# A change to a kernel

A Trainium2 kernel in Tile. Each change is traced through the code before it is run; then its result is given, and at the end why.

## The inputs

From the reference program:

~~~python
D_MODEL = 1024
BATCH = 1
SEQ = 512
DEPTH = 2
CTX_LEN = 256
GRID_W = 64
N_BRANCH = 3
NA_HEADS = 8
NA_DH = 64
NA_KH = 8
NA_KW = 16
MLA_HEADS = 8
MLA_NOPE = 64
MLA_ROPE = 32
MLA_V = 64
MLA_Q_RANK = 384
MLA_KV_RANK = 256
MLA_QBLOCK = 128
LRU_W = 512
LRU_BLOCKS = 8
LRU_BS = LRU_W // LRU_BLOCKS
LRU_C = 8.0
CONV_W = 4
D_FF = 4 * D_MODEL
ROPE_BASE = 10000.0
EPS = 1e-6
NEG = -1e30
NA_WIDTH = NA_HEADS * NA_DH
MLA_WIDTH = MLA_HEADS * MLA_V
MLA_QK = MLA_NOPE + MLA_ROPE
SPLITS = (NA_WIDTH, NA_WIDTH, NA_WIDTH, MLA_Q_RANK, MLA_KV_RANK, MLA_ROPE, LRU_W, LRU_W, N_BRANCH * D_MODEL)
IN_COLS = sum(SPLITS)
kernel_name = "hybrid_na_mla_rglru_prefix_block"
~~~

The reference program's inputs, by name, type and shape:

~~~text
x: float32 [1, 512, 1024]
c: float32 [1, 1024]
ctx: float32 [1, 256, 1024]
c_ctx: float32 [1024]
w_mod: float32 [2, 1024, 6144]
b_mod: float32 [2, 6144]
g_mix: float32 [2, 1024]
g_mlp: float32 [2, 1024]
w_in: float32 [2, 1024, 6304]
na_q_gain: float32 [2, 64]
na_k_gain: float32 [2, 64]
na_rpb: float32 [2, 8, 15, 31]
mla_qa_gain: float32 [2, 384]
w_q_b: float32 [2, 384, 768]
mla_kva_gain: float32 [2, 256]
w_kv_b: float32 [2, 256, 1024]
mla_q_gain: float32 [2, 96]
mla_k_gain: float32 [2, 96]
lru_conv_w: float32 [2, 4, 512]
lru_conv_b: float32 [2, 512]
lru_wa: float32 [2, 2, 8, 64, 64]
lru_ba: float32 [2, 2, 512]
lru_wx: float32 [2, 2, 8, 64, 64]
lru_bx: float32 [2, 2, 512]
lru_lambda: float32 [2, 2, 512]
w_na_o: float32 [2, 512, 1024]
w_mla_o: float32 [2, 512, 1024]
w_lru_o: float32 [2, 512, 1024]
w_o: float32 [2, 1024, 1024]
w_ff1: float32 [2, 1024, 4096]
w_ff2: float32 [2, 4096, 1024]
~~~

## The kernel

This version passes the check below. Parts that the changes do not touch are left out, as marked.

~~~python
import math
from contextlib import ExitStack
import numpy as np
import concourse.bacc as _bacc
import concourse.bass as bass
import concourse.tile as tile
from concourse import mybir
from concourse._compat import with_exitstack
from concourse.bass_utils import run_bass_kernel_spmd
F32 = mybir.dt.float32
F32R = mybir.dt.float32r
BF16 = mybir.dt.bfloat16
I32 = mybir.dt.int32
AF = mybir.ActivationFunctionType
ALU = mybir.AluOpType
AX = mybir.AxisListType.X
D = 1024
LAT = 512
CTX = 256
TOK = LAT + CTX
ROWS = 8
COLS = 64
H = 8
KT = 8
LW = 512
EPS = 1e-6
NEG = -1e30
S_NQ, S_NK, S_NV, S_MQ, S_MKV, S_LU, S_LG, S_G = 0, 512, 1024, 1536, 1920, 2208, 2720, 3232
V_GMIX, V_GMLP, V_BMOD, V_CW, V_CB, V_BA, V_BX, V_LAM = 0, 8, 16, 64, 80, 84, 92, 100
V_QA, V_KVA, V_NAQ, V_NAK, V_MQN, V_MKN = 108, 111, 113, 114, 115, 116
NV = 117
NPG = 46
NRAW = 2
ROPE_PERM = np.concatenate([np.arange(0, 8), np.arange(16, 24), np.arange(8, 16), np.arange(24, 32)])
def _cut(w, c0, m):
    k = w.shape[0]
    return w[:, c0:c0 + m].reshape(k // 128, 128, m).transpose(1, 0, 2)
def _page_shape(key):
    kind = key[0]
    if kind in ("in", "o", "ff1", "ff2", "lru"):
        return 8, 128
    if kind == "tok":
        return key[5], key[3]
    if kind == "qb":
        return key[4], 384
    if kind == "kvb":
        return 2, 512
    if kind == "br":
        return 8, 128
    raise KeyError(kind)
def _page_data(key, a):
    kind, i = key[0], key[1]
    if kind == "in":
        return _cut(a["w_in"][i], key[2], 128)
    if kind == "tok":
        w = _cut(a["w_in"][i], key[2], key[3])[:, key[4]:key[4] + key[5]]
        if key[2] == S_MKV:
            w = np.concatenate([w[:, :, :256], w[:, :, 256:][:, :, ROPE_PERM]], axis=2)
        return w
    if kind == "qb":
        w = a["w_q_b"][i].reshape(384, H, 96)
        w = np.concatenate([w[:, :, :64], w[:, :, 64:][:, :, ROPE_PERM]], axis=2)
        w = w[:, 4 * key[2]:4 * key[2] + 4].reshape(384, 384)
        return _cut(w, 0, 384)[:, key[3]:key[3] + key[4]]
    if kind == "kvb":
        w = a["w_kv_b"][i].reshape(256, H, 128)[:, 4 * key[2]:4 * key[2] + 4]
        w = np.concatenate([w[:, :, :64].reshape(256, 256), w[:, :, 64:].reshape(256, 256)], axis=1)
        return _cut(w, 0, 512)
# ... lines 69 to 86 left out
def _all_keys(depth):
    keys = []
    for i in range(depth):
        for c0, n in ((S_LU, 4), (S_LG, 4), (S_G, 24)):
            keys += [("in", i, c0 + 128 * j) for j in range(n)]
        for half in range(2):
            for base in (S_NK, S_NQ, S_NV):
                keys += [("tok", i, base + 256 * half, 256, 4 * p, 4) for p in range(2)]
            keys += [("qb", i, half, 0, 2), ("qb", i, half, 2, 1), ("kvb", i, half)]
        keys += [("tok", i, S_MQ, 384, 2 * p, 2) for p in range(4)]
        keys += [("tok", i, S_MKV, 288, k0, n) for k0, n in ((0, 3), (3, 3), (6, 2))]
# ... lines 98 to 103 left out
def _offsets(depth):
    off, at = {}, 0
    for k in _all_keys(depth):
        a, b = _page_shape(k)
        off[k] = at
        at += 128 * a * b
    return off, at
def _na_key_tiles(n):
    return {0: [0, 1], 1: [0, 1, 2], 2: [1, 2, 3], 3: [2, 3]}[n]
def _bias_layout():
    col = {}
    at = 0
    for n in range(4):
        col[n] = at
        at += 128 * len(_na_key_tiles(n))
    return col, at
@with_exitstack
def kernel_body(ctx: ExitStack, tc: tile.TileContext, A: dict, order: list, record: bool, tap=None):
# ... lines 122 to 124 left out
    woff, _ = _offsets(depth)
    act, dve, pool, pe = nc.scalar, nc.vector, nc.gpsimd, nc.tensor
    if tap is None:
        tap = lambda *a: None
    LA, LOOK = 4, 1
    mark = getattr(tap, "mark", lambda *a: None)
    cst = ctx.enter_context(tc.tile_pool(name="cst", bufs=1))
    sml = ctx.enter_context(tc.tile_pool(name="sml", bufs=2))
    wp = ctx.enter_context(tc.tile_pool(name="wp", bufs=1))
    tp = ctx.enter_context(tc.tile_pool(name="tp", bufs=1))
    psp = ctx.enter_context(tc.tile_pool(name="psp", bufs=1, space=bass.MemoryType.PSUM))
    drp = ctx.enter_context(tc.tile_pool(name="drp", bufs=1, space=bass.MemoryType.DRAM))
    cnt = [0]
    def nm(s):
        cnt[0] += 1
        return f"{s}_{cnt[0]}"
    def pg(name, dt=F32):
        return tp.tile([128, TOK], dt, tag="t", bufs=NPG, name=nm(name))
    def ld(name):
        return tp.tile([128, TOK], F32, tag="ld", bufs=4, name=nm(name))
    def dps(name):
        return psp.tile([128, 1024], F32, tag="D", bufs=2, name=nm(name))
    def aps(name):
        return psp.tile([128, 512], F32, tag="A", bufs=4, name=nm(name))
    def small(name, shape, dt=F32, bufs=2):
        return sml.tile(shape, dt, tag=name, bufs=bufs, name=nm(name))
    class Stream:
        def __init__(self):
            self.nraw = self.nsp = self.nget = 0
            self.mode = "PD"
            self.raw, self.hl = {}, {}
        def load(self, j):
            while self.nraw <= j and self.nraw < len(order):
                k = order[self.nraw]
                a, b = _page_shape(k)
                t = wp.tile([128, 1024], F32, tag="wr", bufs=NRAW, name=nm("wr"))[:, :a * b]
                nc.sync.dma_start(t, A["wst"][woff[k]:woff[k] + 128 * a * b].rearrange("(p n) -> p n", p=128))
                self.raw[self.nraw] = t
                self.nraw += 1
        def split(self, j):
            while self.nsp <= j and self.nsp < len(order):
                self.load(self.nsp)
                t = self.raw.pop(self.nsp)
                a, b = _page_shape(order[self.nsp])
                hi = wp.tile([128, 1024], F32R, tag="wh", bufs=8, name=nm("wh"))[:, :a * b]
                lo = wp.tile([128, 1024], F32R, tag="wh", bufs=8, name=nm("wl"))[:, :a * b]
                mode = self.mode if self.mode != "alt" else ("AP", "PD")[self.nsp % 2]
                if mode[0] == "A":
                    act.activation(hi, t, AF.Copy)
                else:
                    pool.tensor_scalar(hi, t, 1.0, 0.0, op0=ALU.mult, op1=ALU.add)
                if mode[1] == "D":
                    dve.tensor_tensor(out=lo, in0=t, in1=hi, op=ALU.subtract)
                else:
                    pool.tensor_tensor(out=lo, in0=t, in1=hi, op=ALU.subtract)
                self.hl[self.nsp] = (hi.rearrange("p (a b) -> p a b", a=a), lo.rearrange("p (a b) -> p a b", a=a))
                self.nsp += 1
        def get(self, key):
            if record:
                order.append(key)
            assert order[self.nget] == key, (order[self.nget], key)
            self.split(self.nget)
            self.nget += 1
            return self.hl.pop(self.nget - 1)
        def ahead(self):
            if not record:
                self.split(self.nget + LOOK)
                self.load(self.nget + LOOK + 1)
    W = Stream()
    class Background:
        def __init__(self):
            self.q = []
            self.rate = 1.0
            self.credit = 0.0
        def add(self, g, front=False):
            self.q.insert(0, g) if front else self.q.append(g)
            return g
        def step(self):
            self.credit += self.rate
            while self.credit >= 1:
                self.credit -= 1
                while self.q:
                    if next(self.q[0], self) is self:
                        self.q.pop(0)
                    else:
                        break
        def finish(self, g):
            while g in self.q:
                for _ in self.q[0]:
                    pass
                self.q.pop(0)
            for _ in g:
                pass
    bg = Background()
    ident = cst.tile([128, 128], F32, name="ident")
    ones_f = cst.tile([128, 128], F32, name="ones_f")
    dve.memset(ones_f, 1.0)
    ones = cst.tile([128, 128], F32R, name="ones")
    dve.tensor_copy(ones, ones_f)
    junk = cst.tile([128, TOK], BF16, name="junk")
    junk_a = cst.tile([128, 384], BF16, name="junk_a")
    rope = cst.tile([128, 2, 4, 32], F32, name="rope")
    vec = [cst.tile([128, NV], F32, name=f"vec{i}") for i in range(depth)]
    rep = [cst.tile([128, 64], F32, name=f"rep{i}") for i in range(depth)]
    mods = [cst.tile([128, 2, 48], F32, name=f"mods{i}") for i in range(depth)]
    cT = cst.tile([128, 8, 2], F32, name="cT")
    th_d = [drp.tile([24, 128, TOK], F32, name=f"th_d{i}") for i in range(depth)]
    o_d = [drp.tile([8, 128, TOK], F32, name=f"o_d{i}") for i in range(depth)]
    x_d = drp.tile([8, 128, LAT], F32, name="x_d")
    def spread_c():
        sB[:] = [pg("sB") for _ in range(3)]
        for s in range(2):
            ps = dps("sB")
            for j in range(KT):
                pe.matmul(ps[:, 128 * j:128 * j + 128], sT[:, j, s:s + 1].to_broadcast([128, 128]), ident, start=True, stop=True)
            act.activation(sB[s], ps[:, :768], AF.Copy)
            act.activation(sB[2][:, 256 * s:256 * s + 256], ps[:, 768:], AF.Copy)
    wscp = []
    def load_sc(n):
        for _ in range(n):
            j = len(wscp)
            c = min(768, 8192 - 768 * j)
            t = pg("wsc")
            nc.sync.dma_start(t[:, :c], A["wsc"][:, 768 * j:768 * j + c])
            wscp.append(t)
    nc.sync.dma_start(cT, A["cT"])
    nc.sync.dma_start(ident, A["ident"])
    nc.sync.dma_start(vec[0], A["vec"][0])
    x = []
    for k in range(KT):
        t = pg("x")
        nc.sync.dma_start(t, A["x"][k])
        x.append(t)
    del t
    sT = cst.tile([128, 8, 2], F32, name="sT")
    act.activation(sT, cT, AF.Sigmoid)
    dve.tensor_tensor(out=sT, in0=sT, in1=cT, op=ALU.mult)
# ... lines 262 to 286 left out
    def mods_gen(i):
        for g in range(5 if i == 0 else 0, 16):
            yield from mod_group(i, g, (0, 1) if i < depth - 1 or g < 6 else (0,))
    mbg = Background()
    def split_sb(src, hi, lo):
        act.activation(hi, src, AF.Copy)
        dve.tensor_tensor(out=lo, in0=src, in1=hi, op=ALU.subtract)
    def split_ps(ps, hi, lo, scale=None, late=None):
        if scale is None:
            act.activation(hi, ps, AF.Copy)
        else:
            act.activation(hi, ps, AF.Copy, scale=scale)
        def low():
            if scale is None:
                dve.tensor_tensor(out=lo, in0=ps, in1=hi, op=ALU.subtract)
            else:
                dve.scalar_tensor_tensor(out=lo, in0=ps, scalar=scale, in1=hi, op0=ALU.mult, op1=ALU.subtract)
        low() if late is None else late.append(low)
    def rsqrt_small(y, ss, n, mul):
        v = small("rs_v", [128, 24])[:, :n]
        t = small("rs_t", [128, 24])[:, :n]
        dve.tensor_scalar(v, ss, mul, EPS, op0=ALU.mult, op1=ALU.add)
        yi = y.bitcast(I32)
        dve.tensor_scalar(yi, v.bitcast(I32), 1, None, op0=ALU.arith_shift_right)
        dve.tensor_scalar(yi, yi, -1, 0x5F3759DF, op0=ALU.mult, op1=ALU.add)
        dve.tensor_scalar(v, v, -0.5, None, op0=ALU.mult)
        for _ in range(3):
            dve.tensor_tensor(out=t, in0=y, in1=y, op=ALU.mult)
            dve.tensor_tensor(out=t, in0=t, in1=v, op=ALU.mult)
            dve.scalar_tensor_tensor(out=y, in0=t, scalar=1.5, in1=y, op0=ALU.add, op1=ALU.mult)
    def bc(ap, n):
        return ap.rearrange("p (t o) -> p t o", o=1).to_broadcast([128, ap.shape[1], n])
    def segs(n):
        return ((0, 512), (512, n)) if n > 512 else ((0, n),)
    def mm_T(ps, wh, wl, hi, lo, sg, kts, at=None):
        for k in range(kts):
            for wt, mv in ((wh, hi), (wh, lo), (wl, hi)):
                for a, b in sg:
                    pe.matmul(ps[:, a:b], wt[:, k, :], mv[k][:, a:b], start=k == 0 and wt is wh and mv is hi,
                              stop=k == kts - 1 and wt is wl)
            if k == at:
                W.ahead()
            bg.step()
            mbg.step()
    def T_tile(key, hi, lo, sg, name):
        wh, wl = W.get(key)
        ps = dps(name)
        mm_T(ps, wh, wl, hi, lo, sg, KT, at=0)
        return ps
    class Norm:
        def __init__(self, i, xs, gcol, sccol, shcol, groups):
            self.i, self.xs, self.groups, self.shcol = i, xs, groups, shcol
            self.cols = (gcol, sccol)
            self.ss = [None] * len(groups)
            self.H, self.L, self.G, self.R, self.sq = [None] * KT, [None] * KT, {}, {}, {}
        def stat(self, k, g, spread=False):
            _, a, b = self.groups[g]
            n = b - a
            sq, hi, lo = pg("sq"), pg("sqh", F32R), pg("sql", F32R)
            act.activation(sq[:, :n], self.xs[k][:, a:b], AF.Square)
            if spread:
                pool.tensor_scalar(hi[:, :n], sq[:, :n], 1.0, 0.0, op0=ALU.mult, op1=ALU.add)
                dve.tensor_tensor(out=lo[:, :n], in0=sq[:, :n], in1=hi[:, :n], op=ALU.subtract)
            else:
                split_sb(sq[:, :n], hi[:, :n], lo[:, :n])
            self.sq[k, g] = (hi, lo)
        def sum(self, k, g):
            _, a, b = self.groups[g]
            n = b - a
            if k == 0:
                self.ss[g] = aps("ss")
            hi, lo = self.sq.pop((k, g))
            for mv in (hi, lo):
                pe.matmul(self.ss[g][:, :n], ones, mv[:, :n], start=k == 0 and mv is hi, stop=k == KT - 1 and mv is lo)
        def rstd(self, g):
# ... lines 362 to 370 left out
            self.R[g] = pg("R")
            pool.tensor_tensor(out=self.R[g][:, :n].rearrange("p (t n) -> p t n", n=128),
                               in0=ident.rearrange("p (t n) -> p t n", t=1).to_broadcast([128, nt, 128]),
                               in1=bc(y, 128), op=ALU.mult)
        def spread(self, g):
            _, a, b = self.groups[g]
            n = b - a
            ps = aps("R")
            pe.matmul(ps[:, :n], ones_f, self.R[g][:, :n], start=True, stop=True)
            act.activation(self.R[g][:, :n], ps[:, :n], AF.Copy)
        def gain(self, g, k0=0, k1=8):
            i, s = self.i, self.groups[g][0]
            if g not in self.G:
                self.G[g] = small("G", [128, 8], bufs=4)
            dve.scalar_tensor_tensor(out=self.G[g][:, k0:k1], in0=mods[i][:, s, self.cols[1] + k0:self.cols[1] + k1], scalar=1.0,
                                     in1=vec[i][:, self.cols[0] + k0:self.cols[0] + k1], op0=ALU.add, op1=ALU.mult)
        def scale_x(self, k, g, eng=dve):
            s, a, b = self.groups[g]
            t = pg("xn")
            eng.tensor_tensor(out=t[:, :b - a], in0=self.xs[k][:, a:b], in1=self.R[g][:, :b - a], op=ALU.mult)
            return t
        def shift(self, k, g, t):
            i = self.i
            s, a, b = self.groups[g]
            pool.tensor_scalar(t[:, :b - a], t[:, :b - a], self.G[g][:, k:k + 1],
                               mods[i][:, s, self.shcol + k:self.shcol + k + 1], op0=ALU.mult, op1=ALU.add)
            if self.H[k] is None:
                self.H[k], self.L[k] = pg("h", F32R), pg("l", F32R)
        def split(self, k, g, t):
            s, a, b = self.groups[g]
            split_sb(t[:, :b - a], self.H[k][:, a:b], self.L[k][:, a:b])
# ... lines 402 to 418 left out
    def proj_tok(keys_, hi, lo, toks, N):
# ... lines 420 to 426 left out
        for key in keys_:
            wh, wl = W.get(key)
            nk = _page_shape(key)[0]
            for k in range(nk):
                for t in range(toks):
                    c = slice(128 * t, 128 * t + 128)
                    o = ds_[t][:, :N]
                    pe.matmul(o, hi[kk][:, c], wh[:, k, :], start=kk == 0, stop=False)
                    pe.matmul(o, hi[kk][:, c], wl[:, k, :], start=False, stop=False)
                    pe.matmul(o, lo[kk][:, c], wh[:, k, :], start=False, stop=kk == total - 1)
                kk += 1
                if k == 0:
# ... lines 439 to 442 left out
    def norm_tail(nr, g, wait):
        yield
        nr.sum(6, g)
        yield
        nr.sum(7, g)
        yield from nr.finish(g, wait)
    bias_col, bias_w = _bias_layout()
    class Softmax:
        def __init__(self, S, sg, P, bias):
            self.S, self.sg, self.P, self.bias = S, sg, P, bias
            self.l2, self.nmx = small("l2", [128, 2], bufs=6), small("nmx", [128, 1], bufs=6)
        def maxima(self):
            if self.bias is not None:
                (c0, w0), (c1, w1) = self.sg
                m2 = small("m2", [128, 2], bufs=6)
                dve.tensor_tensor_reduce(out=self.P[:, :w0], in0=self.S[:, c0:c0 + w0], in1=self.bias, scale=1.0, scalar=-3.0e38,
                                         op0=ALU.add, op1=ALU.max, accum_out=m2[:, 0:1])
                dve.reduce_max(m2[:, 1:2], self.S[:, c1:c1 + w1], axis=AX)
                dve.tensor_scalar(self.nmx, m2[:, 0:1], m2[:, 1:2], -1.0, op0=ALU.max, op1=ALU.mult)
            else:
                (c0, w), = self.sg
                dve.reduce_max(self.nmx, self.S[:, c0:c0 + w], axis=AX, negate=True)
        def exp(self):
            if self.bias is not None:
                (c0, w0), (c1, w1) = self.sg
                act.activation(self.P[:, :w0], self.P[:, :w0], AF.Exp, bias=self.nmx, accum_out=self.l2[:, 0:1])
                act.activation(self.P[:, w0:w0 + w1], self.S[:, c1:c1 + w1], AF.Exp, bias=self.nmx, accum_out=self.l2[:, 1:2])
            else:
                (c0, w), = self.sg
                act.activation(self.P[:, :w], self.S[:, c0:c0 + w], AF.Exp, bias=self.nmx, accum_out=self.l2[:, 0:1])
        def scale(self):
            w = sum(n for _, n in self.sg)
            if self.bias is not None:
                dve.tensor_tensor(out=self.l2[:, 0:1], in0=self.l2[:, 0:1], in1=self.l2[:, 1:2], op=ALU.add)
            rl = small("rl", [128, 1], bufs=6)
            dve.reciprocal(rl, self.l2[:, 0:1])
            pool.tensor_scalar(self.P[:, :w], self.P[:, :w], rl, 1.0, op0=ALU.mult, op1=ALU.mult)
    def attn_groups(kind, h, need_ctx):
        out = []
# ... lines 482 to 492 left out
    def v_evac(Vs, t, ps):
        b = 4 * t
        while b < 4 * t + 4:
            e = min(4 * t + 4, (b // 6 + 1) * 6)
            dst = Vs[b // 6][:, 128 * (b % 6):128 * (b % 6) + 128 * (e - b)].rearrange("p (r q d) -> p r q d", q=4, d=64)
            src = ps[:, 64 * (b - 4 * t):64 * (e - 4 * t)].rearrange("p (r q d) -> p r q d", q=2, d=64)
            if e == 4 * t + 4 and b == 4 * t:
                split_ps(src, dst[:, :, 0:4:3, :], dst[:, :, 1:3, :])
            else:
                dve.tensor_copy(dst[:, :, 0:4:3, :], src)
                dve.tensor_tensor(out=dst[:, :, 1:3, :], in0=src, in1=dst[:, :, 0:4:3, :], op=ALU.subtract)
            b = e
    def v_block(Vs, t, h):
        b = 4 * t + h % 4
        return Vs[b // 6][:, 128 * (b % 6):128 * (b % 6) + 128]
    class Pipe:
        def __init__(self, LA, getqk, getv, getbias, geto, fill):
            self.LA, self.getqk, self.getv, self.getbias, self.geto, self.fill = LA, getqk, getv, getbias, geto, fill
            self.pend, self.pv, self.vq, self.soft, self.late = [], {}, [], None, []
        def feed(self, groups):
            for g in groups:
                st = {"g": g}
                for e in range(2):
                    u = (st, e)
                    sm = self.s_step(u)
                    sm.maxima()
                    self.scale()
                    self.fill()
                    self.pop(len(self.pend) >= self.LA, sm)
                    self.pend.append(u)
        def scale(self):
            if self.soft is not None:
                self.soft.scale()
                self.soft = None
        def pop(self, take=True, sm=None):
            if sm is None:
                self.scale()
            u = self.pend.pop(0) if take and self.pend else None
            if u is not None:
                for _ in self.t_step(u):
                    pass
            if sm is not None:
                sm.exp()
                self.soft = sm
            self.flush()
            if u is not None:
                while self.vq:
                    self.v_step(self.vq.pop(0))
                if u[1] == 1:
                    self.vq.append(u[0])
# ... lines 543 to 555 left out
        def flush(self):
            for f in self.late:
                f()
            self.late = []
        def s_step(self, u):
# ... lines 561 to 566 left out
            S = dps("S")
# ... lines 568 to 578 left out
            P = pg("P")
# ... lines 580 to 586 left out
        def t_step(self, u):
            st, e = u
            h, pair, win, union, biased = st["g"]
            P = st.pop(("P", e))
# ... lines 591 to 596 left out
            for p_ in range(len(st["hi"])):
# ... lines 598 to 600 left out
                T = aps("T")
# ... lines 602 to 605 left out
                split_ps(src, st["hi"][p_][:, j0:j0 + m, 128 * e:128 * e + 128],
                         st["lo"][p_][:, j0:j0 + m, 128 * e:128 * e + 128], late=self.late)
                yield
        def v_step(self, st):
            h, pair, win, union, biased = st["g"]
            V = self.getv(h)
# ... lines 612 to 639 left out
    def load_sh(g, js):
        for j in js:
            shp[g, j] = pg("wsh")
            nc.sync.dma_start(shp[g, j], A["wmod"][0, g, j])
# ... lines 644 to 675 left out
    shacc = cst.tile([128, 2, 8, 2], F32, name="shacc")
    def scale_mm(k):
        ps = aps("scp")
        for j in range(KT):
            n = 8 * k + j
            pe.matmul(ps[:, 0:2], wscp[n // 6][:, 128 * (n % 6):128 * (n % 6) + 128], sT[:, j, :], start=j == 0, stop=j == KT - 1)
        return ps
    def scale_add(k, ps):
        dve.tensor_tensor(out=mods[0][:, :, 8 + k], in0=ps[:, 0:2], in1=vec[0][:, V_BMOD + 8 + k:V_BMOD + 9 + k].to_broadcast([128, 2]),
                          op=ALU.add)
        for g in range(2):
            nrm.gain(g, k, k + 1)
    def shift_col(k):
        t, tail = shp.pop((k // 3, k % 3)), shp[k // 3, 3]
        for s in range(2):
            dve.scalar_tensor_tensor(out=junk, in0=t, scalar=1.0, in1=sB[s], op0=ALU.mult, op1=ALU.mult,
                                     accum_out=shacc[:, s, k, 0:1])
            dve.scalar_tensor_tensor(out=junk[:, 0:256], in0=tail[:, 256 * (k % 3):256 * (k % 3) + 256], scalar=1.0,
                                     in1=sB[2][:, 256 * s:256 * s + 256], op0=ALU.mult, op1=ALU.mult,
                                     accum_out=shacc[:, s, k, 1:2])
        m = mods[0][:, :, k]
        dve.tensor_tensor(out=m, in0=shacc[:, :, k, 0], in1=shacc[:, :, k, 1], op=ALU.add)
        dve.tensor_tensor(out=m, in0=m, in1=vec[0][:, V_BMOD + k:V_BMOD + 1 + k].to_broadcast([128, 2]), op=ALU.add)
    def first_k(k):
        for (wh, wl), ps in zip(fw, pss):
            for wt, mv in ((wh, nrm.H), (wh, nrm.L), (wl, nrm.H)):
                for c, (a, b) in enumerate(((0, 512), (512, 768))):
                    o = ps[c][:, :b - a] if isinstance(ps, tuple) else ps[:, a:b]
                    pe.matmul(o, wt[:, k, :], mv[k][:, a:b], start=k == 0 and wt is wh and mv is nrm.H,
                              stop=k == KT - 1 and wt is wl)
# ... lines 706 to 725 left out
    for i in range(depth):
# ... lines 727 to 731 left out
        hi, lo = nrm.H, nrm.L
# ... lines 733 to 795 left out
        def lg_out(f, ps):
            gl[f] = pg("gl")
            if isinstance(ps, tuple):
                for (a, b), p_ in zip(sgq, ps):
                    act.activation(gl[f][:, a:b], p_[:, :b - a], AF.Gelu_apprx_tanh)
            else:
                act.activation(gl[f][:, :nq], ps[:, :nq], AF.Gelu_apprx_tanh)
        def lg_tile(f):
            lg_out(f, T_tile(("in", i, S_LG + 128 * f), hi, lo, sgq, "lg"))
        def lru_gen(fp):
# ... lines 806 to 834 left out
            for d_, f in both:
# ... lines 836 to 843 left out
                else:
# ... lines 845 to 852 left out
                    if nq > 512:
                        dve.tensor_tensor(out=o[:, 512:], in0=o[:, 512:], in1=s[:, 512:], op=ALU.mult)
                    pool.dma_start(o_d[i][f][:, :nq], o[:, :nq])
                    u[f] = uh[f] = ul[f] = gl[f] = None
                yield
        gate_no = [0]
        gq = 8 * len(sgq)
        def gate_gen():
            while gate_no[0] < 24:
                g = gate_no[0]
                gate_no[0] += 1
                wh, wl = W.get(("in", i, S_G + 128 * g))
                t = pg("th")
                for a, b in sgq:
                    ps = aps("gt")
                    for k in range(KT):
                        for wt, mv in ((wh, hi), (wh, lo), (wl, hi)):
                            pe.matmul(ps[:, :b - a], wt[:, k, :], mv[k][:, a:b], start=k == 0 and wt is wh and mv is hi,
                                      stop=k == KT - 1 and wt is wl)
                        if k == 0 and (a, b) == sgq[0]:
                            W.ahead()
# ... lines 874 to 880 left out
        def gate_step(n=1):
            for _ in range(n):
                if gdone[0] < 24 * gq:
                    next(ggen)
                    gdone[0] += 1
        def gate_align():
            while gdone[0] % 8:
                gate_step()
        def gate_tile():
            n = gq - gdone[0] % gq
            for _ in range(n):
                gate_step()
                bg.step()
                mbg.step()
# ... lines 895 to 923 left out
        NA_UNITS = 8 * (4 if last else 6)
        GAFTER = 4
        ustate = [0]
        def na_fill():
            ustate[0] += 1
            want = (24 - GAFTER) * gq
            left = max(want - gdone[0], 0)
            rem = max(NA_UNITS + 3 - ustate[0], 1)
            gate_step((left + rem - 1) // rem)
            bg.step()
        o_na = [None] * 4
        na = {}
        def na_proj(half):
            qk = {}
            for nme, base, toks in (("k", S_NK, 6), ("q", S_NQ, qt)):
                ds_ = proj_tok([("tok", i, base + 256 * half, 256, 4 * p, 4) for p in range(2)], hi, lo, toks, 256)
                pgs = [pg("qk") for _ in range((toks + 2) // 3)]
                view = [t.rearrange("p (t n) -> p t n", n=256) for t in pgs]
# ... lines 942 to 947 left out
                for p in range(len(pgs)):
                    n = min(3, toks - 3 * p) * 256
                    sq = pg("sqs")
                    pool.tensor_tensor(out=sq[:, :n], in0=pgs[p][:, :n], in1=pgs[p][:, :n], op=ALU.mult)
                    dve.reduce_sum(ss[:, 12 * p:12 * p + n // 64], sq[:, :n].rearrange("p (h d) -> p h d", d=64), axis=AX)
                rsqrt_small(r, ss, 24, 1.0 / 64)
                for p in range(len(pgs)):
                    n = min(3, toks - 3 * p) * 256
                    v = pgs[p][:, :n].rearrange("p (h d) -> p h d", d=64)
                    dve.tensor_tensor(out=v, in0=v, in1=bc(r[:, 12 * p:12 * p + n // 64], 64), op=ALU.mult)
                qk[nme] = view
            ds_ = proj_tok([("tok", i, S_NV + 256 * half, 256, 4 * p, 4) for p in range(2)], hi, lo, 6, 256)
            Vs = [pg("V", F32R) for _ in range(4)]
            for t in (4, 5, 0, 1, 2, 3):
                v_evac(Vs, t, ds_[t][:, :256])
            na["V", half] = Vs
            na["qk", half] = qk
        def na_prep(pr):
            qk = na["qk", pr // 2]
            res = []
            for nme, toks in (("q", qt), ("k", 6)):
                a, b = pg(nme + "Th", F32R), pg(nme + "Tl", F32R)
                for c0, c1 in segs(128 * toks):
                    T = aps("qkT")
# ... lines 972 to 979 left out
        def bias_of(h, pair):
            if (h, pair) not in btile:
                btile.clear()
                t = ld("bias")
                a = bias_col[pair[0]]
                nc.sync.dma_start(t[:, :640], A["bias"][i, h, :, a:a + 640])
                btile[h, pair] = t
            return btile[h, pair]
        def na_o(h):
            if o_na[h // 2] is None:
                o_na[h // 2] = pg("o_na")
            return o_na[h // 2]
        def na_qk(h):
            a, b, c, d_ = na["T", h // 2]
            e = h % 2
            return a, b, c, d_, 64 * e, 64 * e + 64
# ... lines 996 to 1027 left out
        ds_ = proj_tok([("tok", i, S_MQ, 384, 2 * p, 2) for p in range(4)], hi, lo, qt, 384)
        ssm = small("ssm", [128, 18])
        dve.memset(ssm, 1.0)
        rm = small("rm", [128, 12])
        mqp = [pg("mqp") for _ in range(qt // 2)]
        mqv = [t.rearrange("p (t n) -> p t n", n=384) for t in mqp]
        for t in range(qt):
            act.activation(mqv[t // 2][:, t % 2, :], ds_[t][:, :384], AF.Copy)
            z = mqv[t // 2][:, t % 2, :]
            dve.scalar_tensor_tensor(out=junk[:, :384], in0=z, scalar=1.0, in1=z, op0=ALU.mult, op1=ALU.mult,
                                     accum_out=ssm[:, t:t + 1])
        bg.finish(dg)
        na.clear()
        tap(f"na{i}", o_na, None)
        for f in range(4):
            pool.dma_start(o_d[i][4 + f][:, :nq], o_na[f][:, :nq])
        o_na = None
        rsqrt_small(rm[:, 0:6], ssm[:, 0:6], 6, 1.0 / 384)
        for p in range(qt // 2):
            dve.tensor_tensor(out=mqv[p], in0=mqv[p], in1=bc(rm[:, 2 * p:2 * p + 2], 384), op=ALU.mult)
        ds_ = proj_tok([("tok", i, S_MKV, 288, k0, n) for k0, n in ((0, 3), (3, 3), (6, 2))], hi, lo, 6, 288)
        kvp = [pg("kvp") for _ in range(3)]
        kvv = [t[:, :576].rearrange("p (t n) -> p t n", n=288) for t in kvp]
        for t in range(6):
            act.activation(kvv[t // 2][:, t % 2, :], ds_[t][:, :288], AF.Copy)
            for c0, c1, j in ((0, 256, 6 + t), (256, 288, 12 + t)):
                z = kvv[t // 2][:, t % 2, c0:c1]
                dve.scalar_tensor_tensor(out=junk[:, c0:c1], in0=z, scalar=1.0, in1=z, op0=ALU.mult, op1=ALU.mult,
                                         accum_out=ssm[:, j:j + 1])
        rsqrt_small(rm[:, 6:12], ssm[:, 6:12], 6, 1.0 / 256)
        for p in range(3):
            dve.tensor_tensor(out=kvv[p][:, :, :256], in0=kvv[p][:, :, :256], in1=bc(rm[:, 6 + 2 * p:8 + 2 * p], 256), op=ALU.mult)
        KR = small("KR", [128, 6, 32], bufs=1)
        for p in range(3):
            z = kvv[p][:, :, 256:288]
            if p < 2:
                tmp = small("ropet", [128, 2, 4, 32])[:, :, 0, :]
                dve.tensor_tensor(out=KR[:, 2 * p:2 * p + 2, :], in0=z, in1=rg[1][:, 0, 2 * p:2 * p + 2, :], op=ALU.mult)
                for hf in range(2):
                    dve.tensor_tensor(out=tmp[:, :, 16 * hf:16 * hf + 16], in0=z[:, :, 16 - 16 * hf:32 - 16 * hf],
                                      in1=rg[1][:, 1, 2 * p:2 * p + 2, 16 * hf:16 * hf + 16], op=ALU.mult)
                dve.tensor_tensor(out=KR[:, 2 * p:2 * p + 2, :], in0=KR[:, 2 * p:2 * p + 2, :], in1=tmp, op=ALU.add)
            else:
                dve.tensor_tensor(out=KR[:, 4:6, :], in0=z,
                                  in1=rep[i][:, 32:64].rearrange("p (a n) -> p a n", a=1).to_broadcast([128, 2, 32]), op=ALU.mult)
        mqT, mkT = ([], []), ([], [])
        def m_T(dst, view, kts, toks, gcol):
            for k in range(kts):
                T = dps("mT")
                for t in range(toks):
                    pe.transpose(T[:, 128 * t:128 * t + 128], view[t // 2][:, t % 2, 128 * k:128 * k + 128], ident)
                a, b = pg("mTh", F32R), pg("mTl", F32R)
                split_ps(T[:, :128 * toks], a[:, :128 * toks], b[:, :128 * toks], vc[:, gcol + k:gcol + k + 1])
                dst[0].append(a)
                dst[1].append(b)
                yield
# ... lines 1084 to 1091 left out
        def mla_proj(half):
            ds_ = proj_tok([("qb", i, half, 0, 2), ("qb", i, half, 2, 1)], mqT[0], mqT[1], qt, 384)
            qp = [pg("qp") for _ in range(qt // 2)]
            ss, r = small("ss24", [128, 24]), small("rr24", [128, 24])
            if qt < 6:
                dve.memset(ss, 1.0)
            for p in range(qt // 2):
                for t in range(2):
                    act.activation(qp[p][:, 384 * t:384 * t + 384], ds_[2 * p + t][:, :384], AF.Copy)
            def squares(pgs, sums, w, n):
                for j in range(n):
                    act.activation(junk_a[:, :w], pgs[j // 8][:, 96 * (j % 8):96 * (j % 8) + w], AF.Square, accum_out=sums[:, j:j + 1])
                    if j % 6 == 5:
                        yield
            if half == 0:
                for _ in squares(qp, ss, 96, 4 * qt):
                    pass
            ds_ = proj_tok([("kvb", i, half)], mkT[0], mkT[1], 6, 512)
            kp = [pg("kp") for _ in range(3)]
            ssk, rk = small("ssk", [128, 24]), small("rk24", [128, 24])
            Vs = [pg("V", F32R) for _ in range(4)]
            for p in (2, 0, 1):
                kv4 = kp[p].rearrange("p (t h d) -> p t h d", t=2, d=96)
                for t in range(2):
                    tt = 2 * p + t
                    kn = ds_[tt][:, :256].rearrange("p (h d) -> p h d", d=64)
                    if tt % 3 == 1:
                        dve.tensor_copy(kv4[:, t, :, :64], kn)
                    else:
                        act.activation(kv4[:, t, :, :64], kn, AF.Copy)
                    v_evac(Vs, tt, ds_[tt][:, 256:512])
            if half == 0:
                for _ in squares(kp, ssk, 64, 24):
                    pass
            ml["V", half] = Vs
            ml["q", half], ml["k", half] = qp, kp
            def chain():
                if half:
                    yield from squares(qp, ss, 96, 4 * qt)
                rsqrt_small(r, ss, 24, 1.0 / 96)
                yield
                for p in range(qt // 2):
                    v = qp[p].rearrange("p (h d) -> p h d", d=96)
                    dve.tensor_tensor(out=v, in0=v, in1=bc(r[:, 8 * p:8 * p + 8], 96), op=ALU.mult)
                    q4 = qp[p].rearrange("p (t h d) -> p t h d", t=2, d=96)
                    for t in range(2):
                        z = q4[:, t, :, 64:96]
                        if p < 2:
                            tb = rg[0][:, :, 2 * p + t, :]
                            tmp = small("ropet", [128, 2, 4, 32])
                            dve.tensor_tensor(out=tmp[:, 0], in0=z, in1=tb[:, 0:1, :].to_broadcast([128, 4, 32]), op=ALU.mult)
                            for hf in range(2):
                                dve.tensor_tensor(out=tmp[:, 1, :, 16 * hf:16 * hf + 16], in0=z[:, :, 16 - 16 * hf:32 - 16 * hf],
                                                  in1=tb[:, 1:2, 16 * hf:16 * hf + 16].to_broadcast([128, 4, 16]), op=ALU.mult)
                            dve.tensor_tensor(out=z, in0=tmp[:, 0], in1=tmp[:, 1], op=ALU.add)
                        else:
                            dve.tensor_tensor(out=z, in0=z, in1=rep[i][:, 0:32].rearrange("p (a n) -> p a n", a=1).to_broadcast([128, 4, 32]),
                                              op=ALU.mult)
                    yield
                if half:
                    yield from squares(kp, ssk, 64, 24)
                s3 = ssk.rearrange("p (t h) -> p t h", h=4)
                dve.tensor_tensor(out=s3, in0=s3, in1=bc(ssm[:, 12:18], 4), op=ALU.add)
                rsqrt_small(rk, ssk, 24, 1.0 / 96)
                yield
                for p in range(3):
                    kv3 = kp[p].rearrange("p (h d) -> p h d", d=96)
                    dve.tensor_tensor(out=kv3[:, :, :64], in0=kv3[:, :, :64], in1=bc(rk[:, 8 * p:8 * p + 8], 64), op=ALU.mult)
                    kv4 = kp[p].rearrange("p (t h d) -> p t h d", t=2, d=96)
                    for t in range(2):
                        tt = 2 * p + t
                        dve.tensor_tensor(out=kv4[:, t, :, 64:96], in0=KR[:, tt:tt + 1, :].to_broadcast([128, 4, 32]),
                                          in1=bc(rk[:, 4 * tt:4 * tt + 4], 32), op=ALU.mult)
                    yield
            return chain()
        def mla_prep(h):
            res = ml["T", h] = [0, 96]
            for nme, toks in (("q", qt), ("k", 6)):
                pgs = ml[nme, h // 4]
                a, b = pg(nme + "Th", F32R), pg(nme + "Tl", F32R)
                for c0, c1 in segs(128 * toks):
                    T = aps("qkT")
                    for t in range(c0 // 128, c1 // 128):
                        v = pgs[t // 2].rearrange("p (t h d) -> p t h d", t=2, d=96)
                        pe.transpose(T[:96, 128 * t - c0:128 * t + 128 - c0], v[:, t % 2, h % 4, :], ident)
                    split_ps(T[:96, :c1 - c0], a[:96, c0:c1], b[:96, c0:c1], gml[:96] if nme == "q" else None)
                    yield
                res[-2:-2] = [a, b]
        mark(f"L{i} mla qkv 0")
        chs = [bg.add(mla_proj(0))]
        bg.rate = 1
        gate_tile()
        chs.append(mla_proj(1))
        mqT = mkT = None
        bg.add(mla_prep(0))
        while gdone[0] < 24 * gq:
            gate_tile()
        bg.finish(bg.add(iter(())))
        hi = lo = None
        mark(f"L{i} mla att 0")
        o_mla = [None] * 4
        def mla_o(h):
            if o_mla[h // 2] is None:
                o_mla[h // 2] = pg("o_mla")
            return o_mla[h // 2]
        def mla_fill():
            bg.step()
            mbg.step()
# ... lines 1200 to 1219 left out
        def th_load(s):
            if s < 24 and s not in th:
                b, g0, m = steps[s]
                th[s] = ld("thr")
                nc.sync.dma_start(th[s][:, :nq], th_d[i][g0 + m][:, :nq])
# ... lines 1225 to 1240 left out
        def branch_tile(s):
# ... lines 1242 to 1244 left out
            if m % 2 == 0:
                wcur[0] = W.get(("br", i, b, m // 2))
            wh, wl = wcur[0]
            m2 = m % 2
            ps = dps("br")
            mm_T(ps, wh[:, 4 * m2:4 * m2 + 4], wl[:, 4 * m2:4 * m2 + 4], src[b][0], src[b][1], sgq, 4,
                 at=0 if m2 == 0 else None)
            t = th.pop(s)
# ... lines 1253 to 1258 left out
            if b == 1:
                pool.tensor_tensor(out=y[m][:, :nq], in0=y[m][:, :nq], in1=t[:, :nq], op=ALU.add)
            else:
                dve.tensor_tensor(out=y[m][:, :nq], in0=y[m][:, :nq], in1=t[:, :nq], op=ALU.add)
# ... lines 1263 to 1279 left out
        bg.add(s1, front=True)
# ... lines 1281 to 1313 left out
        LEAD = 4 if last else 3
# ... lines 1315 to 1320 left out
        for c in range(4):
            uh, ul, ut = [None] * 8, [None] * 8, [None] * 8
            def ff1(m, sg):
                ps = T_tile(("ff1", i, 8 * c + m), h2, l2_, sg, "f1")
                a, b = sg[0][0], sg[-1][1]
                if uh[m] is None:
                    uh[m], ul[m] = pg("uh", F32R), pg("ul", F32R)
                t = pg("rl")
                act.activation(t[:, a:b], ps[:, a:b], AF.Relu)
                pool.tensor_tensor(out=t[:, a:b], in0=t[:, a:b], in1=t[:, a:b], op=ALU.mult)
                split_sb(t[:, a:b], uh[m][:, a:b], ul[m][:, a:b])
            m0 = 0
# ... lines 1333 to 1355 left out
            for g, (s, a, b) in enumerate(two):
                for m in range(8):
# ... lines 1358 to 1360 left out
                    if g == 0:
                        pool.dma_start(x_d[m], x[m][:, :LAT])
                    nxt.stat(m, g)
                    if m > 1:
# ... lines 1365 to 1372 left out
def _host(a):
# ... lines 1374 to 1394 left out
    vec = np.zeros((depth, 128, NV), f)
    rep = np.zeros((depth, 128, 64), f)
    for i in range(depth):
        def put(c, v):
            v = np.asarray(v).reshape(-1, 128).T
            vec[i, :, c:c + v.shape[1]] = v
# ... lines 1401 to 1413 left out
        put(V_MKN, np.concatenate([a["mla_k_gain"][i][:64], np.ones(64, f)]))
        rep[i, :, :32] = a["mla_q_gain"][i][64:][ROPE_PERM]
        rep[i, :, 32:] = a["mla_k_gain"][i][64:][ROPE_PERM]
    out["vec"], out["rep"] = vec, rep
    t = np.arange(LAT)
    col, row = t // ROWS, t % ROWS
# ... lines 1420 to 1422 left out
    cs, sn = np.cos(ang).astype(f), np.sin(ang).astype(f)
    tb = np.stack([np.concatenate([cs, cs], 1), np.concatenate([-sn, sn], 1)])
    out["rope"] = np.ascontiguousarray(tb.reshape(2, 4, 128, 32).transpose(2, 0, 1, 3))
    out["ident"] = np.eye(128, dtype=f)
    bcol, bw = _bias_layout()
# ... lines 1428 to 1445 left out
def _declare(nc, host):
    aps = {k: nc.dram_tensor(k, v.shape, F32, kind="ExternalInput").ap() for k, v in host.items()}
    aps["out"] = nc.dram_tensor("out_0_dram", (KT, 128, LAT), F32, kind="ExternalOutput").ap()
    return aps
def build(nc, host, tap=None):
    order = []
    try:
        tmp = _bacc.Bacc("TRN2", target_bir_lowering=False, num_devices=1)
        aps = _declare(tmp, host)
        with tile.TileContext(tmp) as tc:
            kernel_body(tc, aps, order, True)
            raise _Recorded()
    except _Recorded:
        pass
    aps = _declare(nc, host)
    with tile.TileContext(nc) as tc:
        kernel_body(tc, aps, order, False, tap)
def kernel(**inputs):
    a = {k: np.asarray(v) for k, v in inputs.items()}
    host = _host(a)
    nc = _bacc.Bacc("TRN2", target_bir_lowering=False, num_devices=1)
    build(nc, host)
    r = run_bass_kernel_spmd(nc, [host], core_ids=[0])
    o = np.asarray(r.results[0]["out_0_dram"]).reshape(D, LAT).T
    o = o.reshape(COLS, ROWS, D).transpose(1, 0, 2).reshape(1, LAT, D)
    return np.ascontiguousarray(o)
~~~

## The check

Each version is built for the chip and then run in the instruction-level simulator with its race detector on. The run must end, and the outputs must be finite and agree with the reference within bounds. A version can fail by a data race, a semaphore race, a deadlock, NaN or inf, wrong values, a read of memory that it has not written, or a refusal by the build. The simulator fills memory that was never written with NaN and refuses most reads of bytes that still belong to an earlier tile. Tile gives a tile its slot at its first write; tiles of one tag take their slots in the order in which the code first writes them, while other ready work may be reordered; a deadlock over slots is found when the kernel is built. The race detector takes semaphore waits and drains, with what follows from them, as order. Queue order serves between TensorE's matmuls and transposes, except in the row-tile case below; on another engine it does not order a compute instruction's write after an earlier compute instruction's read, whatever the distance. It also counts as data races, when nothing orders them, two engines on one PSUM bank and 32-partition quadrant, reads included; two matmuls from different row tiles of one tiling mode into one bank and quadrant; and two Pool instructions in which different Q7 cores both read or both write the same 16 partitions, the cores being counted from each operand's start partition. A wait on an engine's compute instruction covers its earlier compute instructions. Most reads of SBUF or PSUM bytes last written under another tensor's name are refused, padding included.

## Change 1, to the kernel above

~~~diff
--- before.py
+++ after.py
@@ -29,7 +29,7 @@
 V_GMIX, V_GMLP, V_BMOD, V_CW, V_CB, V_BA, V_BX, V_LAM = 0, 8, 16, 64, 80, 84, 92, 100
 V_QA, V_KVA, V_NAQ, V_NAK, V_MQN, V_MKN = 108, 111, 113, 114, 115, 116
 NV = 117
-NPG = 46
+NPG = 48
 NRAW = 2
 ROPE_PERM = np.concatenate([np.arange(0, 8), np.arange(16, 24), np.arange(8, 16), np.arange(24, 32)])
 def _cut(w, c0, m):
@@ -166,8 +166,8 @@
                 self.load(self.nsp)
                 t = self.raw.pop(self.nsp)
                 a, b = _page_shape(order[self.nsp])
-                hi = wp.tile([128, 1024], F32R, tag="wh", bufs=8, name=nm("wh"))[:, :a * b]
-                lo = wp.tile([128, 1024], F32R, tag="wh", bufs=8, name=nm("wl"))[:, :a * b]
+                hi = wp.tile([128, 1024], F32R, tag="wh", bufs=7, name=nm("wh"))[:, :a * b]
+                lo = wp.tile([128, 1024], F32R, tag="wh", bufs=7, name=nm("wl"))[:, :a * b]
                 mode = self.mode if self.mode != "alt" else ("AP", "PD")[self.nsp % 2]
                 if mode[0] == "A":
                     act.activation(hi, t, AF.Copy)
@@ -222,7 +222,7 @@
     ones = cst.tile([128, 128], F32R, name="ones")
     dve.tensor_copy(ones, ones_f)
     junk = cst.tile([128, TOK], BF16, name="junk")
-    junk_a = cst.tile([128, 384], BF16, name="junk_a")
+    junk_a = cst.tile([128, 96], BF16, name="junk_a")
     rope = cst.tile([128, 2, 4, 32], F32, name="rope")
     vec = [cst.tile([128, NV], F32, name=f"vec{i}") for i in range(depth)]
     rep = [cst.tile([128, 64], F32, name=f"rep{i}") for i in range(depth)]
~~~

### Trace

1. The diff, in order.
   - `NPG = 46` becomes 48: two more slots of tag "t", each [128, 768] of 4 bytes.
   - Both `wh` tiles in `Stream.split` go from `bufs=8` to `bufs=7`: one less slot of 4096 bytes, and the hi/lo pairs now share an odd ring.
   - `junk_a` goes from 384 to 96 BF16 columns. No semaphore, PSUM tag or key order is edited.

2. Space delta. Tag "t" gains 2 × 3072 = 6144 bytes. `wh` loses 4096. `junk_a` goes from 768 to 192 bytes, losing 576. Net +1472 bytes per partition.

3. Does the total still fit? The Trainium skill's SBUF page gives 224 KiB less 16 KiB of descriptor scratch, so about 212,800 bytes.
   - Large tags: "t" 48 × 3072 = 147456; "ld" 4 × 3072 = 12288; "wr" 2 × 4096 = 8192; "wh" 7 × 4096 = 28672. Sum 196608, leaving about 16,200.
   - Printed constants: ident, ones_f and ones 1536; junk 1536; junk_a 192; rope 1024; vec 936; rep 512; mods 768; cT and sT 128; shacc 128. Sum 6760, leaving about 9,400.
   - Printed small tags: rs_v and rs_t 384; G 128; l2, nmx, m2 and rl 144; ssm 144; rm 96; KR 768; ropet 2048; ss24, rr24, ssk and rk24 768. Sum 4480, leaving about 5,000 before rounding of the tiniest tiles.
   - The declarations of `rg` (at least two tables of up to 1024 bytes), the `ss`/`r` of `na_proj` and the LRU small tiles are left out. The full total cannot be formed. The printed part fits, and the margin is the open risk.

4. Does any writer of `junk_a` exceed 96 columns? The printed writer is `act.activation(junk_a[:, :w], ..., AF.Square, accum_out=sums[:, j:j + 1])`. Calls pass w = 96 with `qp` and w = 64 with `kp`. At j = 0, 12 and 23 the destination is the same [0:w], so the bound 96 is met exactly. All are ScalarE writes, nothing printed reads the result, and the overlap between calls is the same at either width. The 384-wide sum in the MLA q part uses `junk[:, :384]` on VectorE, a different and unchanged tile. Closed for printed lines.

5. Does a ring of 7 `wh` slots starve? In the plain case, get(0) splits key 0: hi takes slot 0, lo slot 1. `W.ahead()` at k == 0 splits key 1 into slots 2 and 3. Key 2 takes 4 and 5. Key 3's hi takes 6, and its lo takes whichever slot key 0 freed. Pairs need not be adjacent, since `hl` stores two separate views. Four tiles are live at a time for a current and a next pair.

6. Interleaved holders. `gate_gen` holds its pair across yields while a foreground projection may hold another, plus one looked-ahead pair: 2 + 2 + 2 = 6, below 7. `branch_tile` keeps `wcur[0]` for two m values, then drops it; with a second tile's pair and a looked-ahead pair it is again 6. A looked-ahead tile that must wait does not block the matmuls that free older tiles, because those read pairs split earlier in tag order.

7. The largest holder is the opening: `for (wh, wl), ps in zip(fw, pss)` keeps every pair of `fw` until k = 7. Four pairs would need 8 tiles and deadlock with 7 slots; three need 6. The line that fills `fw` is left out. Indirect evidence: tag "D" has 2 buffers and "A" has 4. `first_k` takes either a D tile or a tuple of two A tiles. Four outputs would use 2 D and all 4 A, leaving none for `ps = aps("scp")` of `scale_mm`, if that runs between the `first_k` calls; the placement is unseen. Three outputs use 2 D and 2 A. The printed lines show no fourth pair.

8. Can two more pages cause a cycle or stale read? Every tile of tag "t" is written before use as before, and additional slots only release waits earlier. Sizes and partial-write patterns per tile do not change. Reuse of a slot is still gated by the releases of its earlier tile, and the same holds for `wh`, so no race arises there.

9. Weighing. No printed line gives a wrong value, race or stale read. Two possibilities remain: a space refusal in the unseen small tiles, and an unseen four-pair `fw`. The riskiest changed access is the 96-column write of `junk_a`, closed by the calls `squares(qp, ss, 96, 4 * qt)` and `squares(kp, ssk, 64, 24)`. The forecast is a pass.

Verdict before the run: it passes the check (chance of passing: 75 in 100).

### Result

The version deadlocked.

~~~text
DeadlockException: Deadlock detected!
Tile wl_229_1239 (needed by I-1241, InstTensorTensor from kernel.py::177) is waiting for a slot of tag 'wh' of pool 'wp' (bufs=7); all of that tag's slots are held by wh_199_1065, wh_209_1136, wh_216_1190, wh_228_1238, wl_200_1066, wl_210_1137, wl_217_1191.
Tile wr_259_1397 (needed by I-1398, InstDMACopy from kernel.py::161) is waiting for a slot of tag 'wr' of pool 'wp' (bufs=2); all of that tag's slots are held by wr_218_1194, wr_230_1242.
Tile lr_239_1298 (needed by I-1300, InstMatmult from kernel.py::817) is waiting for a slot of tag 'A' of pool 'psp' (bufs=4); all of that tag's slots are held by gt_227_1234, lr_235_1277, lr_236_1278, lr_238_1297.
If the tiles on a line above must be live at the same time, raise bufs= for their tag or give some of them another tag.
  line 1467, in kernel: build(nc, host)
  line 1461, in build: with tile.TileContext(nc) as tc:
~~~

## Trying a fix

The first line of the message says that `wl_229_1239`, written by the VectorE subtract of `Stream.split` at line 177, finds all seven `wh` slots held: pairs 199/200, 209/210 and 216/217, plus its own hi half `wh_228_1238`. That is three complete pairs and one half, so this split needs eight slots; `bufs=7` on the two `wh` lines set off the fault. Steps 6 and 7 counted at most six here. The `wr` wait (two slots) and the `A` wait (four, one `gt` and three `lr` tiles) have unchanged counts and likely stand behind the blocked split. A repair must supply the eighth slot for 4096 bytes. Taking back one of the two new pages gives 3072, and one `ropet` buffer gives 1024, so the space total stays that of the failing version.

~~~diff
--- before.py
+++ after.py
@@ -30,5 +30,5 @@
 V_QA, V_KVA, V_NAQ, V_NAK, V_MQN, V_MKN = 108, 111, 113, 114, 115, 116
 NV = 117
-NPG = 48
+NPG = 47
 NRAW = 2
 ROPE_PERM = np.concatenate([np.arange(0, 8), np.arange(16, 24), np.arange(8, 16), np.arange(24, 32)])
@@ -167,6 +167,6 @@
                 t = self.raw.pop(self.nsp)
                 a, b = _page_shape(order[self.nsp])
-                hi = wp.tile([128, 1024], F32R, tag="wh", bufs=7, name=nm("wh"))[:, :a * b]
-                lo = wp.tile([128, 1024], F32R, tag="wh", bufs=7, name=nm("wl"))[:, :a * b]
+                hi = wp.tile([128, 1024], F32R, tag="wh", bufs=8, name=nm("wh"))[:, :a * b]
+                lo = wp.tile([128, 1024], F32R, tag="wh", bufs=8, name=nm("wl"))[:, :a * b]
                 mode = self.mode if self.mode != "alt" else ("AP", "PD")[self.nsp % 2]
                 if mode[0] == "A":
@@ -1062,5 +1062,5 @@
             z = kvv[p][:, :, 256:288]
             if p < 2:
-                tmp = small("ropet", [128, 2, 4, 32])[:, :, 0, :]
+                tmp = small("ropet", [128, 2, 4, 32], bufs=1)[:, :, 0, :]
                 dve.tensor_tensor(out=KR[:, 2 * p:2 * p + 2, :], in0=z, in1=rg[1][:, 0, 2 * p:2 * p + 2, :], op=ALU.mult)
                 for hf in range(2):
@@ -1139,5 +1139,5 @@
                         if p < 2:
                             tb = rg[0][:, :, 2 * p + t, :]
-                            tmp = small("ropet", [128, 2, 4, 32])
+                            tmp = small("ropet", [128, 2, 4, 32], bufs=1)
                             dve.tensor_tensor(out=tmp[:, 0], in0=z, in1=tb[:, 0:1, :].to_broadcast([128, 4, 32]), op=ALU.mult)
                             for hf in range(2):
~~~

Eight `wh` slots hold the four pairs, as in the passing kernel, so `wl_229_1239` gets its place. One extra page and the 96-column `junk_a` remain. Space is that of the failing version: 4096 more, less 3072 and 1024. Each `ropet` tile is written and read by consecutive VectorE instructions with no yield between, so one buffer cannot form a cycle. The open risks are the space total itself and a left-out use of `ropet`; both look moderate to small. Chance of passing: 84 in 100.

The patched version passed the check.

The pass confirms that eight `wh` slots end the deadlock and that 47 pages with one `ropet` buffer fit; the patched version was not run on a chip. The patch cures the fault for the check. It gives up one of the two new pages and the overlap of two `ropet` tiles; no run tested either hunk alone, so neither is proven necessary. "Steps 6 and 7 counted at most six here" leaves something out: step 7 also named 8 tiles, as a possible case for `fw` alone. "A repair must supply the eighth slot" is too strict: a smaller `LOOK` would ask for fewer pairs, and no run tried it.

## Why change 1 failed

`get` on key j leaves `nget` at j+1, and `W.ahead()` calls `self.split(self.nget + LOOK)` with `LOOK` = 1, so it splits through key j+2. That is three pairs, six tiles; one older pair still unreleased makes eight.

The message gives the rule: a tile needs a free slot of its tag. `bufs=8` had room for exactly those four pairs before the change. Which instruction keeps the oldest pair alive is not named.

On a chip. The build stops while the instructions are being ordered, so no program exists and nothing reaches a chip.

The trace in hindsight. Step 5 went wrong where it let the first `W.ahead()` stop at key 1 and concluded "Four tiles are live at a time". After get(0), `nget` is 1, so `split(2)` runs and both keys 1 and 2 are split. That is six tiles live, not the "four" claimed.

Step 6 repeated the error with "one looked-ahead pair": 2 + 2 + 2 should be 2 + 2 + 4 = 8, above 7. Putting numbers into `self.nget += 1` and `self.split(self.nget + LOOK)` shows it. Step 6 also said that a waiting looked-ahead tile does not block the matmuls that free older tiles. That did not hold here: the looked-ahead `wl_229_1239` waited, none of the seven holders was released, and with eight slots the deadlock was gone.

Step 7 looked for a fourth pair only in `fw`, although the look-ahead supplies it elsewhere. Its possible shortage at `fw` is not what the message reports, and the patched version has 8 slots.

Step 3's sums recount correctly, and step 4's width bound holds for the printed calls. Step 9 was wrong to say that only two possibilities remained, a space refusal and a four-pair `fw`, and to rank the `junk_a` write as the riskiest change: the look-ahead shortage on `wh` was a third possibility, and its forecast of a pass was false.

To carry over. When a ring that feeds a look-ahead stream is reduced, put numbers into the counter after its increment to get the tiles one consumer holds, then add the pairs of any interleaved consumer, and compare the sum with the new `bufs`. A sum above `bufs` means that some tile has to wait; the build deadlocks only where the release it waits for cannot come before it gets its slot.
